# A change to a kernel

A Trainium2 kernel in raw Bass. Each change is traced through the code before it is run; then its result is given, and at the end why.

## The inputs

From the reference program:

~~~python
D_MODEL = 1024
BATCH = 1
SEQ = 128
DEPTH = 2
DEC_BATCH = 1
DEC_SEQ = 256
PAST_LEN = 128
GRID_W = 64
N_MIXERS = 2
N_HYENA_LAYERS = (DEPTH + 1) // 2
N_ATTN_LAYERS = DEPTH // 2
SHORT_CONV = 3
FILTER_HIDDEN = 64
N_BANDS = 16
POS_EMB_DIM = 1 + 2 * N_BANDS
DECAY_TARGET = 1e-2
FAST_DECAY_PCT = 0.3
SLOW_DECAY_PCT = 1.5
N_HEADS = 16
HEAD_DIM = D_MODEL // N_HEADS
WIN_ROWS = 8
WIN_COLS = 16
Q_BLOCK = 128
N_GROUPS = 4
EXPERTS_PER_GROUP = 4
N_EXPERTS = N_GROUPS * EXPERTS_PER_GROUP
TOP_K = 2
D_EXPERT = 512
DEEPNORM_ALPHA = (2 * DEPTH) ** 0.25
DEEPNORM_BETA = (8 * DEPTH) ** -0.25
LN_EPS = 1e-5
kernel_name = 'hybrid_hyena_natten_hmoe_diffusion_step'
~~~

The reference program's inputs, by name, type and shape:

~~~text
x_prompt: float32 [1, 128, 1024]
x_sample: float32 [1, 256, 1024]
cache_k: float32 [1, 1, 16, 128, 64]
cache_v: float32 [1, 1, 16, 128, 64]
c: float32 [1, 1024]
c_ctx: float32 [1024]
w_ada: float32 [2, 1024, 6144]
b_ada: float32 [2, 6144]
ln_g: float32 [2, 2, 1024]
ln_b: float32 [2, 2, 1024]
hy_w_in: float32 [1, 1024, 3072]
hy_b_in: float32 [1, 3072]
hy_conv_w: float32 [1, 3, 3072]
hy_conv_b: float32 [1, 3072]
hy_f_w1: float32 [1, 33, 64]
hy_f_b1: float32 [1, 64]
hy_f_w2: float32 [1, 64, 64]
hy_f_b2: float32 [1, 64]
hy_f_w3: float32 [1, 64, 2048]
hy_f_freq: float32 [1, 64]
hy_decay: float32 [1, 2048]
hy_d: float32 [1, 1024]
hy_w_out: float32 [1, 1024, 1024]
hy_b_out: float32 [1, 1024]
na_w_qkv: float32 [1, 1024, 3072]
na_b_qkv: float32 [1, 3072]
na_rpb: float32 [1, 16, 15, 31]
na_w_out: float32 [1, 1024, 1024]
na_b_out: float32 [1, 1024]
moe_w_group: float32 [2, 1024, 4]
moe_b_group: float32 [2, 4]
moe_w_expert: float32 [2, 1024, 16]
moe_b_expert: float32 [2, 16]
moe_w_up: float32 [2, 16, 1024, 1024]
moe_w_down: float32 [2, 16, 512, 1024]
~~~

## The kernel

This version passes the check below. Parts that the changes do not touch are left out, as marked.

~~~python
import math
from contextlib import ExitStack
import numpy as np
import concourse.bass as bass
from concourse import mybir
D = 1024
KT = D // 128
PROMPT, SAMPLE = 128, 256
TOK = PROMPT + SAMPLE
TT = TOK // 128
COND = [0, 1, 1]
DEPTH = 2
# ... lines 13 to 21 left out
FH, FEAT = 64, 33
ALPHA = (2 * DEPTH) ** 0.25
LN_EPS = 1e-5
PAD = TOK + 3
# ... lines 26 to 28 left out
RING = 6
SETS = 3
ADA_W, IN_W, OUT_W, QKV_W = 12, 6, 2, 6
MOE_W = 3 * EXPERTS
COND_SEG = [("cond0", 0, 0, 1), ("cond1", 0, 1, 1), ("cond2", 0, 2, 2),
# ... lines 34 to 36 left out
def place_weights():
    turn, last, loads = list(range(RING)), {}, {}
    at = 0
    for name, n in ([("cond0", 1), ("cond1", 1), ("cond2", 2)]
                    + [p for s in range(IN_W) for p in ((f"in_{s}", 1), (f"cond{3 + s}", COND_SEG[3 + s][3]))]
# ... lines 42 to 55 left out
            W_PREV.append(last.get(slot))
            last[slot] = len(W_SLOT) - 1
place_weights()
def ending(l):
    return [(f"out{l}_00", 1), (f"out{l}_01", 1), (f"out{l}_10", 1), (f"xf{l}_0", 2), (f"out{l}_11", 1), (f"logit{l}_0", 1), (f"tok{l}_0", 2),
            (f"out{l}_20", 1), (f"xf{l}_1", 2), (f"out{l}_21", 1), (f"logit{l}_1", 1), (f"tok{l}_1", 2),
# ... lines 62 to 70 stand in the diff
    G_AT[_name] = _at
    _at += _n
def bank_of(g):
    shift = 0
    for first, fixed, bank in (("out0_00", "xf0_2", 4), ("xm1_0", "xm1_0", 0), ("out1_00", "xf1_2", 4)):
        if g >= G_AT[first]:
            shift = bank - G_AT[fixed] % 8
    return (g + shift) % 8
def ada_row(n):
    return 0 if n == 0 else 2 * n - 1
def ada_col(n, count):
    return min(2 * n + 2, 2 * count - 1)
V_ADA, V_CC, V_CS, V_BQK = 0, 96, 104, 112
# ... lines 84 to 90 stand in the diff
MC_IOTA = MC_PREF + 4
MC_ROW = MC_IOTA + SLOT_TOK
MC_COLS = MC_ROW + 1
def shape_constants():
    def tables(L):
        w = 2 * np.pi * (np.arange(L) + 0.5) / (2 * L)
        a = np.outer(np.arange(L), w)
        return np.cos(a), np.sin(a)
# ... lines 99 to 101 left out
    cp, sp = tables(PROMPT)
    dft = np.concatenate([tiles(cs), tiles(ss), tiles(cs.T / SAMPLE), tiles(ss.T / SAMPLE),
                          cp, sp, cp.T / PROMPT, sp.T / PROMPT], axis=1).astype(np.float32)
    feats, ts = [], []
    for L in (PROMPT, SAMPLE):
        pos = np.arange(L, dtype=np.float32)[:, None]
        t = pos / np.float32(L - 1)
        bands = np.linspace(1e-4, 15, 16, dtype=np.float32)
        ang = np.float32(2.0 * math.pi / L) * pos * bands
        feats.append(np.concatenate([t, np.cos(ang), -np.sin(ang)], axis=-1))
        ts.append(t[:, 0])
    feat = np.concatenate(feats).T.astype(np.float32)
    cols = np.zeros((128, 8), np.float32)
    cols[:, 0:3] = -np.concatenate(ts).reshape(3, 128).T
    cols[:, 3:6] = 1.0
    cols[0, 3] = cols[0, 4] = 0.0
    moe = np.zeros((128, MC_COLS), np.float32)
    moe[:, MC_TRI:MC_TRI + 128] = np.triu(np.ones((128, 128)), 1)
    moe[:, MC_ONES:MC_ONES + 128] = 1.0
    moe[:, MC_PREF:MC_PREF + 4] = [4, 3, 2, 1]
    moe[:, MC_IOTA:MC_IOTA + SLOT_TOK] = np.arange(SLOT_TOK)
    moe[:, MC_ROW] = np.arange(128) % SLOT_TOK
    return {"k_dft": dft, "k_moe": moe}, feat, cols
def side_by_side(A, feat, cols):
    vectors = np.concatenate([A[n].reshape(-1, 128) for n in ("b_ada", "c_ctx", "c")]
# ... lines 127 to 138 stand in the diff
    start = np.clip(col - WIN_COLS // 2, 0, GRID_W - WIN_COLS)
    band = (col[None] >= start[:, None]) & (col[None] < start[:, None] + WIN_COLS)
    row = np.arange(ROWS)
    dr = row[None] - row[:, None] + WIN_ROWS - 1
    dc = np.clip(col[None] - col[:, None], 1 - WIN_COLS, WIN_COLS - 1) + WIN_COLS - 1
    table = np.concatenate([rpb.reshape(HEADS, -1), np.full((HEADS, 1), NEG, np.float32)], axis=1)
    where = dr[:, None, :, None] * (2 * WIN_COLS - 1) + dc[None, :, None, :]
    where = np.where(band[None, :, None, :], where, table.shape[1] - 1).reshape(2, 128, SAMPLE)
    laid = table[:, where].reshape(PAIRS, 2, 2, 128, SAMPLE).transpose(2, 0, 3, 1, 4)
    return np.ascontiguousarray(laid.reshape(2 * PAIRS, 128, 2, SAMPLE))
def build(nc, A, y_prompt, y_sample, new_k, new_v):
    f32, i32 = mybir.dt.float32, mybir.dt.int32
# ... lines 151 to 154 left out
    with ctx:
        origin = (nc.sbuf_base + 31) // 32 * 32
        def at(name, shape, offset, dt=f32):
            return nc.alloc_sbuf_tensor_at(name, shape, dt, offset=origin + offset)
        RA = RING * 16384
        RX0 = RA + 12288 + 12384
        RTOK = RX0 + 12384
        RK = RTOK + 12288
        RM = RK + 24576
        RS = RM + 15872
        ring = [at(f"ring{r}", [128, 4096], r * 16384) for r in range(RING)]
        ring += [at("ring6", [128, 4096], RA), at("ring7", [128, 4096], RA + 16384), at("ring8", [128, 4096], RK + 8192)]
        hT = at("hT", [128, KT, TOK], RA)
        hT0 = at("hT0", [128, KT, TOK], RTOK)
# ... lines 169 to 179 stand in the diff
        pos_all = at("pos_all", [128, 2, TOK], RK)
# ... lines 181 to 193 stand in the diff
        rows = at("rows", [128, 3, D], RK)
        rows_moe = at("rows_moe", [128, 3, D], RK + 8192)
        PT = at("PT", [128, 2, 2, 384], RK)
        bm = at("bm", [128, 3, 2, 384], RK + 6144)
        vctx = at("vctx", [128, D], RK + 15360)
        dft = at("dft", [128, DFT_COLS], RM)
        kctxT = at("kctxT", [128, KT, 128], RM)
        P = at("P", [128, 3, 2, 384], RM + 4096)
        nmax = at("nmax", [128, 48], RM + 13312)
        bv = at("bv", [128, D], RM + 8192)
        kst = at("kst", [128, D], RK + 20480)
        wr = at("wr", [128, KT, 20], RM)
# ... lines 206 to 245 left out
        skip = at("skip", [128, D], o); o += 8192
# ... lines 247 to 258 left out
        ps = [ctx.enter_context(nc.psum_tensor(f"bank{i}", [128, 512], f32)) for i in range(8)]
# ... lines 260 to 263 left out
        group_ready = sem("group_ready")
        evacuated = [sem(f"evacuated{b}") for b in range(8)]
        first_in, x_in, filt_in, rows_in, rows_moe_in, moe_in, att_in, dft_in = (
            sem(n) for n in ("first_in", "x_in", "filt_in", "rows_in", "rows_moe_in", "moe_in", "att_in", "dft_in"))
        scond_ready, mod_ready, scond_zero = sem("scond_ready"), sem("mod_ready"), sem("scond_zero")
        cond_sum_ready = sem("cond_sum_ready")
        marg_ready, mh_ready, decay_ready, taps_ready = (
            sem(n) for n in ("marg_ready", "mh_ready", "decay_ready", "taps_ready"))
        mlp_in, dabs_in, hdif_ready = sem("mlp_in"), sem("dabs_in"), sem("hdif_ready")
# ... lines 273 to 306 left out
        def wait_group(eng, g):
            eng.wait_ge(group_ready, g + 1)
# ... lines 309 to 314 left out
        def _(sp):
# ... lines 316 to 327 left out
            def wait_slot_free(i):
# ... lines 329 to 331 left out
                for l in range(DEPTH):
                    m = W_AT[f"moe{l}"]
                    if m <= j < m + MOE_W:
                        sp.wait_ge(expert_done[l], (j - m) // 3 + 1)
                        return
                sp.wait_ge(group_ready, last_group(j) + 1)
# ... lines 338 to 341 left out
            def load_biases():
                sp.wait_ge(ln_done, TT * 2)
                for m in range(2 * PAIRS):
                    if m >= 3:
                        sp.wait_ge(max_ready, 2 * (PAIRS + m - 2))
                    sp.dma_start(bm[:, m % 3, :, 0:SAMPLE], A["na_bias"][m]).then_inc(bias_in[m % 3], 16)
            def experts(l):
                up, down = A["moe_w_up"][l], A["moe_w_down"][l]
                first = W_AT[f"moe{l}"]
                def piece(i, src):
                    sp.dma_start(w_view(i, 4, 1024), src.rearrange("o (k p) n -> p (o k) n", p=128)
                                 ).then_inc(w_loaded[W_SLOT[i]], 16)
                def expert(e, i0):
                    for c in range(3):
                        src = (up[bass.ds(e, 1), c * 512:(c + 1) * 512, :] if c < 2 else down[bass.ds(e, 1), :, :])
# ... lines 357 to 363 left out
                sp.wait_ge(group_ready, G_AT[f"tok{l}_2"] + 2)
                sp.wait_ge(ln_done, TT * (2 * l + 1))
                expert(2, first + 6)
                with sp.Fori(1, EXPERTS // SETS) as p:
                    for n in range(SETS):
                        sp.wait_ge(expert_done[l], SETS * p + n - 2)
                        expert(SETS * p + n, first + 3 * n)
                sp.wait_ge(expert_done[l], EXPERTS - SETS)
                expert(EXPERTS - 1, first)
            def rows_after_experts(l):
                sp.wait_ge(expert_done[l], EXPERTS - 1)
                for src, r in ((A["ln_g"][l, 1], 1), (A["ln_b"][l, 1], 2)):
                    sp.dma_start(rows_moe[:, r, :], bass.AP(src.tensor, src.offset, [[0, 128], [1, D]])).then_inc(rows_moe_in, 16)
            def cond(k):
                seg, l, n0, count = COND_SEG[k]
                for n in range(count):
                    load(W_AT[seg] + n, A["w_ada"][l][:, (n0 + n) * 512:(n0 + n + 1) * 512], 8)
# ... lines 381 to 396 stand in the diff
            for s in range(OUT_W):
                load(W_AT["out0"] + s, A["hy_w_out"][0][:, s * 512:(s + 1) * 512], 8)
            experts(0)
            for s in range(QKV_W):
                if s == 3:
                    rows_after_experts(0)
                load(W_AT["qkv"] + s, A["na_w_qkv"][0][:, s * 512:(s + 1) * 512], 8)
            for s in range(OUT_W):
                load(W_AT["out1"] + s, A["na_w_out"][0][:, s * 512:(s + 1) * 512], 8)
            experts(1)
            rows_after_experts(1)
            for t in (1, 2, 0):
                if t == 0:
                    sp.wait_ge(pool_ln, 1)
                else:
                    sp.wait_ge(ln_done, 3 * TT + t)
                dst = y_prompt[0] if t == 0 else y_sample[0, (t - 1) * 128:t * 128, :]
                sp.dma_start(dst, x[:, t, :]).then_inc(y_out, 16)
            sp.wait_ge(y_out, 48)
        @block.gpsimd
        def _(pool):
            def row_to_all(dst, src, n):
                return pool.dma_start(dst, bass.AP(src.tensor, src.offset, [[0, 128], [1, n]]))
            for n in range(6):
                t, h = divmod(n, 2)
# ... lines 422 to 428 stand in the diff
                q, h = divmod(n, 2)
                hs = slice(h * 512, (h + 1) * 512)
                for r in range(1 + h):
                    pool.wait_ge(tmp_ready, 2 * n + r + 1)
                    nc.gpsimd.tensor_tensor(Y[:, q, r, hs], Y[:, q, r, hs], ytmp[n % 2][:, r, :], (ALU.subtract, ALU.add)[r]
                                            ).then_inc(Y_moved, 1)
            def load_rows(l, bias):
                row_to_all(rows[:, 0, :], bias, D).then_inc(rows_in, 16)
                row_to_all(rows[:, 1, :], A["ln_g"][l, 0], D).then_inc(rows_in, 16)
                row_to_all(rows[:, 2, :], A["ln_b"][l, 0], D).then_inc(rows_in, 16)
            def moe_side(l):
                S = moe_sems[l]
                pool.dma_start(wr[:, :, 0:4], A["moe_w_group"][l].rearrange("(k p) n -> p k n", p=128)).then_inc(moe_in, 16)
                pool.dma_start(wr[:, :, 4:20], A["moe_w_expert"][l].rearrange("(k p) n -> p k n", p=128)).then_inc(moe_in, 16)
                row_to_all(br[:, 0:4], A["moe_b_group"][l], 4).then_inc(moe_in, 16)
                row_to_all(br[:, 4:20], A["moe_b_expert"][l], 16).then_inc(moe_in, 16)
                pool.dma_start(mc[:], A["k_moe"]).then_inc(moe_in, 16)
# ... lines 446 to 451 left out
                with pool.Fori(0, total) as g:
                    pool.wait_ge(S["ysb_ready"], g + 1)
                    for c in range(2):
                        nc.gpsimd.tensor_tensor(yg[:, c, :], ysb[:], gate_s[:, c, :], ALU.mult).then_inc(S["yg_ready"], 1)
            pool.wait_ge(Y_ready, 3)
            load_rows(0, A["hy_b_out"])
            pool.wait_ge(group_ready, G_AT["inv"] + KT)
            moe_side(0)
            pool.wait_ge(ln_done, TT * 2)
            pool.dma_start(kctxT[:], A["cache_kT"].rearrange("(k p) t -> p k t", p=128)).then_inc(att_in, 16)
            pool.dma_start(vctx[:].rearrange("t (h d) -> t h d", d=DH),
                           A["cache_v"][0, 0].rearrange("h t d -> t h d")).then_inc(att_in, 16)
            row_to_all(bv[:], A["na_b_qkv"][:, 2 * D:3 * D], D).then_inc(att_in, 16)
# ... lines 465 to 474 left out
            def affine_last():
                pool.wait_ge(rows_moe_in, 64)
                pool.wait_ge(norm_done, 2 * TT * 3 + 2)
                nc.gpsimd.tensor_tensor(x[:, 0, :], x[:, 0, :], rows_moe[:, 1, :], ALU.mult).then_inc(affine_half, 1)
                pool.wait_ge(affine_half, 1)
                nc.gpsimd.tensor_tensor(x[:, 0, :], x[:, 0, :], rows_moe[:, 2, :], ALU.add).then_inc(pool_ln, 1)
            affine_last()
        @block.tensor
        def _(pe):
            def bank(g):
                if g >= 8:
                    wait_evacuated(pe, g - 8)
                return ps[bank_of(g)]
            def mm(out, lhsT, rhs, first=True, last=True):
                return nc.tensor.matmul(out, lhsT, rhs, start=first, stop=last)
            def cond(name, l, n0, count):
                for n in range(count + 1):
                    if n < count:
                        i = W_AT[name] + n
                        out = bank(G_AT[name] + ada_row(n))
                        wait_weights(pe, i)
                        w = w_view(i, 8, 512)
                        for k in range(KT):
                            q = slice(32 * (k % 4), 32 * (k % 4) + 32)
                            last = mm(out[q, :], scond[:, k, :], w[:, k, :], k < 4, k >= 4)
                        last.then_inc(group_ready, 1)
                    if n >= 1:
                        out = bank(G_AT[name] + ada_col(n - 1, count))
                        wait_evacuated(pe, G_AT[name] + ada_row(n - 1))
                        for f in range(4):
                            last = mm(out[:, 2 * f:2 * f + 2],
                                      arow_at[l][:, (n0 + n - 1) % 2, f * 128:(f + 1) * 128], cond_sum[:])
                        last.then_inc(group_ready, 1)
            def gates(name, l, first_col, conds=(0, 1)):
                for c in conds:
                    for h in range(2):
                        g = G_AT[name] + 2 * (c - conds[0]) + h
                        out = bank(g)
                        for j in range(4):
                            col = mod[l][:, first_col + 4 * h + j, c:c + 1]
                            last = mm(out[:, j * 128:(j + 1) * 128], col.to_broadcast([128, 128]), ident[:])
                        last.then_inc(group_ready, 1)
            def transpose_tiles(name, src, count):
                for j in range(count):
                    out = bank(G_AT[name] + j)
                    for t in range(TT):
                        last = nc.tensor.transpose(out[:, t * 128:(t + 1) * 128], src[:, t, j * 128:(j + 1) * 128], ident[:])
                    last.then_inc(group_ready, 1)
            def turn_tile(name, src, t):
                for h in range(2):
                    out = bank(G_AT[name] + h)
                    for j in range(4):
                        last = nc.tensor.transpose(out[:, j * 128:(j + 1) * 128], src(4 * h + j, t), ident[:])
                    last.then_inc(group_ready, 1)
            def x_block(j, t):
                return x[:, t, j * 128:(j + 1) * 128]
            def to_tokens(name, src):
                for t in range(TT):
                    for h in range(2):
                        out = bank(G_AT[name] + 2 * t + h)
                        for j in range(4):
                            last = nc.tensor.transpose(out[:, j * 128:(j + 1) * 128], src(4 * h + j, t), ident[:])
# ... lines 537 to 558 stand in the diff
            Si = dft[:, 1536:2048].rearrange("p (k f) -> p k f", k=2)
            Cp, Sp, Cpi, Spi = (dft[:, 2048 + 128 * q:2176 + 128 * q] for q in range(4))
            def spectrum_into(out, q, h, cos_src, sin_src):
                cs = slice(h * 512, (h + 1) * 512)
                for r, src in enumerate((cos_src, sin_src)):
                    if q == 0:
                        last = mm(out[r][:, :], (Cp, Sp)[r], src[:, 0, cs])
                    else:
                        for k in range(2):
# ... lines 568 to 585 stand in the diff
                wait_weights(pe, i)
                w = w_view(i, 8, 512)
                for f in range(4):
                    out = bank(G_AT[f"in_{s}"] + f)
# ... lines 590 to 595 stand in the diff
            wait_all_evacuated(pe, G_AT["dft0"])
            for n in range(6):
                out = [bank(G_AT[f"dft{n}"] + r) for r in range(2)]
                spectrum_into(out, n // 2, n % 2, tok, tok)
                if n % 2 == 1:
                    cond(*COND_SEG[9 + n // 2])
            pe.wait_ge(Y_ready, 3)
            pe.wait_ge(Y_moved, 9)
            for j in range(KT):
                out = bank(G_AT["inv"] + j)
                js = slice(j * 128, (j + 1) * 128)
                mm(out[:, 0:128], Y[:, 0, 0, js], Cpi, True, False)
                mm(out[:, 0:128], Y[:, 0, 1, js], Spi, False, True)
                n = 0
                for q in range(2):
                    for r in range(2):
                        last = mm(out[:, 128:TOK], Y[:, 1 + q, r, js], (Ci, Si)[r][:, q, :], n == 0, n == 3)
                        n += 1
                last.then_inc(group_ready, 1)
# ... lines 615 to 617 left out
            def project_out(l, src):
                def half(t, h):
# ... lines 620 to 622 left out
                    out = bank(G_AT[f"out{l}_{t}{h}"])
                    for k in range(KT):
                        last = mm(out[:, :], src[:, k, t * 128:(t + 1) * 128], w[:, k, :], k == 0, k == KT - 1)
                    last.then_inc(group_ready, 1)
                def turn(t):
                    for h in range(2):
# ... lines 629 to 632 left out
                        last.then_inc(group_ready, 1)
                def logits(t):
# ... lines 635 to 639 left out
                    last.then_inc(group_ready, 1)
# ... lines 641 to 662 left out
                last.then_inc(group_ready, 1)
# ... lines 664 to 666 left out
            def moe(l):
# ... lines 668 to 685 left out
                last.then_inc(group_ready, 1)
# ... lines 687 to 720 left out
                def expert(e, nb, base):
# ... lines 722 to 756 left out
                    mm(ps[0][0:2, 0:2], ident[:, 0:2], ident[:, 0:2]).then_inc(expert_done[l], 1)
# ... lines 758 to 798 left out
            for s in range(4):
# ... lines 800 to 802 left out
                for f in range(4):
# ... lines 804 to 806 left out
                    last.then_inc(group_ready, 1)
            for h in range(2):
# ... lines 809 to 811 left out
                for t in range(TT):
# ... lines 813 to 815 left out
                    last.then_inc(group_ready, 1)
            for h in range(2):
# ... lines 818 to 820 left out
                last.then_inc(group_ready, 1)
# ... lines 822 to 876 left out
        def _(act):
# ... lines 878 to 881 left out
            def cond(name, l, n0, count):
                for n in range(count + 1):
                    if n < count:
                        g = G_AT[name] + ada_row(n)
                        wait_group(act, g)
                        nc.scalar.activation(arow_at[l][:, (n0 + n) % 2, :], ps[bank_of(g)][:, :], ACT.Copy
                                             ).then_inc(evacuated[g % 8], 1)
                    if n >= 1:
                        g = G_AT[name] + ada_col(n - 1, count)
                        f = 4 * (n0 + n - 1)
                        wait_group(act, g)
                        nc.scalar.activation(mod[l][:, f:f + 4, :].rearrange("p f c -> p (f c)"), ps[bank_of(g)][:, 0:8],
                                             ACT.Copy).then_inc(evacuated[g % 8], 1)
# ... lines 895 to 901 stand in the diff
            act.wait_ge(marg_ready, 2)
            nc.scalar.activation(mh2[:], marg[:], ACT.Sin).then_inc(mh_ready, 1)
            decays(1)
            cond(*COND_SEG[1])
            decays(2)
            cond(*COND_SEG[2])
            def spectrum_sin(q):
                for h in range(2):
# ... lines 910 to 917 stand in the diff
                    wait_group(act, g)
                    for c, (a, b) in enumerate(((0, PROMPT), (PROMPT, TOK))):
                        last = nc.scalar.activation(dst[:, j, a:b], ps[bank_of(g)][:, a:b], ACT.Identity,
                                                    bias=mod[l][:, shift + j, c:c + 1], scale=mod[l][:, scale + j, c:c + 1])
# ... lines 922 to 930 stand in the diff
                wait_group(act, g)
                if n >= 2:
                    act.wait_ge(z_used, n - 1)
                for a, b, at_ in SEQ_AT:
# ... lines 935 to 940 stand in the diff
            act.wait_ge(u_ready, 1)
            for n in range(6):
                g = G_AT["ut"] + n
                wait_group(act, g)
                nc.scalar.activation(tok[:, n // 2, (n % 2) * 512:(n % 2 + 1) * 512], ps[bank_of(g)][:, :], ACT.Copy
                                     ).then_inc(evacuated[g % 8], 1)
            for k in (9, 10, 11):
                cond(*COND_SEG[k])
            def normalize(n, t):
# ... lines 950 to 954 left out
                spans = [(x[:, t, hs], hs) for hs in (slice(0, 512), slice(512, 1024))] if n % 2 == 0 else acc_spans(t)
# ... lines 956 to 959 left out
            def modulate_upper(name, l, shift, scale, t):
# ... lines 961 to 963 left out
                for j in range(4):
                    last = nc.scalar.activation(hT[:, 4 + j, t * 128:(t + 1) * 128], ps[bank_of(g)][:, j * 128:(j + 1) * 128], ACT.Identity,
# ... lines 966 to 973 left out
            def moe(l):
# ... lines 975 to 984 left out
                nc.scalar.activation(gate_s[:].rearrange("p c n -> p (c n)"), ps[bank_of(g)][:, :], ACT.Copy).then_inc(evacuated[g % 8], 1)
# ... lines 986 to 991 left out
                for k in range(2):
                    nc.scalar.activation(wk_all[:, k, :], ps[6 + k][:, 0:TOK], ACT.Copy).then_inc(spread_evac, 1)
# ... lines 994 to 998 left out
                nc.scalar.activation(pos_all[:, 1, :], ps[7][:, 0:TOK], ACT.Copy).then_inc(spread_evac, 1)
# ... lines 1000 to 1022 left out
            for j in range(KT):
                g = G_AT["qk"] + KT + j
                wait_group(act, g)
                nc.scalar.activation(kT[:, j, :], ps[bank_of(g)][:, 0:TOK], ACT.Identity,
                                     bias=VT[:, V_BQK + KT + j:V_BQK + KT + j + 1]).then_inc(evacuated[g % 8], 1)
# ... lines 1028 to 1031 left out
            for h in range(2):
                g = G_AT["kctx"] + h
                wait_group(act, g)
                nc.scalar.activation(kst[:, h * 512:(h + 1) * 512], ps[bank_of(g)][:, :], ACT.Copy).then_inc(evacuated[g % 8], 1)
# ... lines 1036 to 1067 left out
        def _(dve):
            v = nc.vector
            steps = [0]
            def link(ins):
                steps[0] += 1
                ins.then_inc(dve_step, 1)
                dve.wait_ge(dve_step, steps[0])
# ... lines 1075 to 1077 left out
            v.tensor_reduce(cond_sum[:], ident[:].rearrange("p (j m) -> p m j", m=32)[:, 0:2, :], AX, ALU.add
                            ).then_inc(cond_sum_ready, 1)
            def cond_done(l, first, to, seg):
                name, _, _, count = seg
                wait_all_evacuated(dve, G_AT[name] + 2 * count)
                link(v.tensor_tensor(mod[l][:, first:to, :], mod[l][:, first:to, :],
                                     VT[:, V_ADA + 48 * l + first:V_ADA + 48 * l + to].unsqueeze(2
                                     ).to_broadcast([128, to - first, 2]), ALU.add))
                for a in (8, 32):
                    if first <= a < to:
                        link(v.tensor_scalar_add(mod[l][:, a:a + 8, :], mod[l][:, a:a + 8, :], 1.0))
                        if (l, a) != (0, 8):
                            norm = 8 * (2 * l if a == 32 else 2 * l - 1)
                            ln_g, ln_b = (VT[:, at_ + norm:at_ + norm + 8].unsqueeze(2).to_broadcast([128, 8, 2]) for at_ in (V_LNG, V_LNB))
                            link(v.tensor_tensor(fold[:], mod[l][:, a:a + 8, :], ln_b, ALU.mult))
                            link(v.tensor_tensor(mod[l][:, a - 8:a, :], mod[l][:, a - 8:a, :], fold[:], ALU.add))
                            link(v.tensor_tensor(mod[l][:, a:a + 8, :], mod[l][:, a:a + 8, :], ln_g, ALU.mult))
            dve.wait_ge(mlp_in, 16)
            two_pi = 2.0 * math.pi
            c1 = float(np.float32(6.28125))
            c2 = float(np.round((two_pi - c1) * 2 ** 20) / 2 ** 20)
            c3 = float(np.float32(two_pi - c1 - c2))
            magic = float(1.5 * 2 ** 23)
# ... lines 1101 to 1114 stand in the diff
                                           ).then_inc(dabs_ready, 1)
            for t in range(TT):
                dve.wait_ge(decay_ready, t + 1)
                for h in range(2):
                    n = 2 * t + h
                    hs = slice(h * 512, (h + 1) * 512)
                    g = G_AT[f"filt{t}"] + 2 * h
                    if n >= 2:
                        dve.wait_ge(hdif_ready, n - 1)
                    for d in range(2):
                        wait_group(dve, g + d)
                        v.tensor_tensor(ftmp[n % 2][:, d, :], ps[bank_of(g + d)][:, :],
                                        decay[:, t, d * D + h * 512:d * D + (h + 1) * 512], ALU.mult
# ... lines 1128 to 1131 left out
                    link(v.scalar_tensor_tensor(out=hsum[:, t, hs], in0=ftmp[n % 2][:, 1, :], scalar=cols[:, 3 + t:4 + t],
                                                in1=ftmp[n % 2][:, 0, :], op0=ALU.mult, op1=ALU.add))
                v.memset(credit[:, 2:3], 0.0).then_inc(taps_ready, 1)
            dve.wait_ge(taps_ready, 3)
            def spectrum_cos(q):
                dve.wait_ge(dft_in, 32)
                for h in range(2):
                    g = G_AT[f"filtK{q}"] + 2 * h
# ... lines 1140 to 1146 stand in the diff
                for n in range(4):
                    g = G_AT[name] + n
                    wait_group(dve, g)
                    v.tensor_copy(gate[:, n // 2, (n % 2) * 512:(n % 2 + 1) * 512], ps[bank_of(g)][:, :]).then_inc(evacuated[g % 8], 1)
            def modulate_even(name, l, shift, scale, dst=hT):
                for j in range(0, KT, 2):
                    g = G_AT[name] + j
                    wait_group(dve, g)
                    for c, (a, b) in enumerate(((0, PROMPT), (PROMPT, TOK))):
                        last = v.tensor_scalar(dst[:, j, a:b], ps[bank_of(g)][:, a:b], mod[l][:, scale + j, c:c + 1],
                                               mod[l][:, shift + j, c:c + 1], ALU.mult, ALU.add)
# ... lines 1158 to 1171 stand in the diff
                link(v.scalar_tensor_tensor(out=a[:, 1:1 + W], in0=z[:, 0:W], scalar=tap[0], in1=a[:, 1:1 + W],
                                            op0=ALU.mult, op1=ALU.add))
                dst = (x0T[:, j, 1:1 + W], uT[:, j, 1:1 + W], a[:, 1:1 + W])[part]
# ... lines 1175 to 1180 stand in the diff
                        ins.then_inc(u_ready, 1)
                    else:
                        link(ins)
            for n in range(6):
                q, h = divmod(n, 2)
                hs = slice(h * 512, (h + 1) * 512)
                gc = G_AT[f"dft{n}"]
# ... lines 1188 to 1192 left out
                link(v.tensor_tensor(Y[:, q, 0, hs], uc[:, :], K[:, q, 0, hs], ALU.mult))
                v.tensor_tensor(ytmp[n % 2][:, 0, :], us[:, :], K[:, q, 1, hs], ALU.mult).then_inc(tmp_ready, 1)
                v.tensor_tensor(Y[:, q, 1, hs], uc[:, :], K[:, q, 1, hs], ALU.mult).then_inc(evacuated[gc % 8], 1)
                dve.wait_ge(evacuated[gc % 8], gc // 8 + 1)
                v.tensor_tensor(ytmp[n % 2][:, 1, :], us[:, :], K[:, q, 0, hs], ALU.mult).then_inc(evacuated[(gc + 1) % 8], 1)
                wait_evacuated(dve, gc + 1)
                if h == 0:
                    v.memset(credit[:, 5:6], 0.0).then_inc(tmp_ready, 1)
                    v.tensor_tensor(Y[:, q, 1, hs], Y[:, q, 1, hs], ytmp[n % 2][:, 1, :], ALU.add).then_inc(Y_ready, 1)
# ... lines 1202 to 1204 left out
            cond_done(0, 16, 48, COND_SEG[5])
            cond_done(1, 0, 48, COND_SEG[11])
            v.memset(credit[:, 4:5], 0.0).then_inc(mod_ready, 1)
            dve.wait_ge(mod_ready, 2)
            for j in range(KT):
# ... lines 1210 to 1215 left out
            def gates_b():
                for n in range(2):
                    g = G_AT["gm1b"] + n
                    wait_group(dve, g)
                    v.tensor_copy(gate[:, 1, n * 512:(n + 1) * 512], ps[bank_of(g)][:, :]).then_inc(evacuated[g % 8], 1)
# ... lines 1221 to 1230 left out
            def affine_b(t, r):
                v.tensor_tensor(x[:, t, :], x[:, t, :], r[:, 2, :], ALU.add).then_inc(ln_done, 1)
# ... lines 1233 to 1247 left out
            def residual(l):
                dve.wait_ge(rows_in, 48 * l + 48)
                if l == 0:
                    dve.wait_ge(x_in, 32)
# ... lines 1252 to 1259 left out
                def add_projection(t):
                    for h in range(OUT_W):
# ... lines 1262 to 1264 left out
                        v.tensor_tensor(tmp[:, h, :], ps[bank_of(g)][:, :], gate[:, COND[t], hs], ALU.mult).then_inc(evacuated[g % 8], 1)
# ... lines 1266 to 1286 left out
            def moe(l):
# ... lines 1288 to 1306 left out
                v.tensor_tensor(Msel[:, 0:TT, :], M12[:, 0:TT, :], M12[:, TT:2 * TT, :], ALU.add).then_inc(M_ready, 1)
# ... lines 1308 to 1316 left out
                v.tensor_tensor(wk[:, 1, :], wk[:, 0, :], ex[:, 12:15], ALU.mult).then_inc(wk_ready, 1)
# ... lines 1318 to 1326 left out
                v.scalar_tensor_tensor(out=pos[:], in0=nbase[:, 16:32].unsqueeze(1).to_broadcast([128, TT, 16]),
                                       scalar=float(SLOT_TOK), in1=rk, op0=ALU.mult, op1=ALU.add).then_inc(evacuated[g % 8], 1)
# ... lines 1329 to 1332 left out
                v.tensor_reduce(idxf[:].rearrange("p k t -> p (k t)"), t96[:], AX, ALU.add).then_inc(idx_ready, 1)
                dve.wait_ge(idx_ready, l + 1)
                def one_hot(n):
# ... lines 1336 to 1344 left out
                    v.tensor_tensor(hot[:], oh2[:, 0, :, :], oh2[:, 1, :, :], ALU.add).then_inc(S["oh_ready"], 1)
# ... lines 1346 to 1358 left out
                v.tensor_copy(pos_all[:, 0, :], ps[6][:, 0:TOK]).then_inc(spread_evac, 1)
# ... lines 1360 to 1362 left out
                with dve.Fori(0, total) as g:
                    one_hot(g + 2)
                    dve.wait_ge(S["sa_ready"], g + 1)
                    v.tensor_tensor(he[:], sa[:], ps[0][:, 128:256], ALU.mult).then_inc(S["he_ready"], 1)
# ... lines 1367 to 1370 left out
                    v.scalar_tensor_tensor(out=ohk[:], in0=pos_all[:, 0, :], scalar=srow[:], in1=wk_all[:, 0, :],
                                           op0=ALU.is_equal, op1=ALU.mult).then_inc(S["ohk_ready"], 1)
                    dve.wait_ge(S["combined"], g * 2 + 2)
                    v.scalar_tensor_tensor(out=ohT[:].rearrange("p t n -> p (t n)"), in0=pos_all[:, 1, :], scalar=srow[:],
                                           in1=wk_all[:, 1, :], op0=ALU.is_equal, op1=ALU.mult).then_inc(S["ohk_ready"], 1)
# ... lines 1376 to 1392 left out
            for n in range(2):
                g = G_AT["gm1a"] + n
                wait_group(dve, g)
                v.tensor_copy(gate[:, 0, n * 512:(n + 1) * 512], ps[bank_of(g)][:, :]).then_inc(evacuated[g % 8], 1)
# ... lines 1397 to 1402 left out
            for j in range(KT):
                g = G_AT["qk"] + j
                wait_group(dve, g)
                v.tensor_scalar(qT[:, j, :], ps[bank_of(g)][:, 0:TOK], VT[:, V_BQK + j:V_BQK + j + 1], DH ** -0.5,
                                ALU.add, ALU.mult).then_inc(evacuated[g % 8], 1)
            dve.wait_ge(att_in, 48)
            for n in range(6):
# ... lines 1410 to 1413 left out
                v.tensor_tensor(tok[:, t, hs], ps[bank_of(g)][:, :], bv[:, hs], ALU.add).then_inc(evacuated[g % 8], 1)
# ... lines 1415 to 1441 left out
            def heads_out(w):
                t, half = divmod(w, 2)
# ... lines 1444 to 1488 left out
~~~

## The check

Each version is built for the chip and then run in the instruction-level simulator with its race detector on. The run must end, and the outputs must be finite and agree with the reference within bounds. A version can fail by a data race, a semaphore race, a deadlock, NaN or inf, wrong values, a read of memory that it has not written, or a refusal by the build. The simulator fills memory that was never written with NaN and refuses most reads of bytes that still belong to an earlier tile.

## Change 1, to the kernel above

~~~diff
--- before.py
+++ after.py
@@ -62,9 +62,10 @@
             (f"gf{l}", 1), (f"xf{l}_2", 2), (f"logit{l}_2", 1), (f"tok{l}_2", 2), (f"rank{l}", 1)]
 G_AT = {}
 _at = 0
-for _name, _n in [("mlp0", 1), ("cond0", 2), ("mlp1", 1), ("cond1", 2), ("filt0", 4), ("filt1", 4), ("cond2", 4), ("filt2", 4),
-                  ("filtK0", 4), ("xm0", 8), ("filtK1", 4), ("filtK2", 4),
-                  *[p for s in range(IN_W) for p in ((f"in_{s}", 4), (f"cond{3 + s}", 2 * COND_SEG[3 + s][3]))],
+for _name, _n in [("mlp0", 1), ("mlp1", 1), ("cond0", 2), ("filt0", 4), ("cond1", 2), ("filt1", 4), ("cond2", 4), ("filt2", 4),
+                  ("xm0", 8),
+                  *[p for s in range(IN_W) for p in ((f"in_{s}", 4), *([(f"filtK{q}", 4) for q in range(3)] if s == 0 else []),
+                                                     (f"cond{3 + s}", 2 * COND_SEG[3 + s][3]))],
                   ("ut", 6), ("dft0", 2), ("dft1", 2), ("cond9", 2), ("dft2", 2), ("dft3", 2), ("cond10", 2),
                   ("dft4", 2), ("dft5", 2), ("cond11", 2), ("inv", 8), ("gm0", 4), *ending(0),
                   ("xm1_0", 2), ("xm1_1", 2), ("gm1a", 2), ("xm1_2", 2), ("gm1b", 2), ("qk", 16), ("v", 6), ("kctx", 2), *ending(1)]:
@@ -84,7 +85,7 @@
 V_BIN, V_CW, V_CB = 128, 152, 224
 V_LNG, V_LNB = 248, 280
 V_COLS = 312
-MLP_W1, MLP_W2, MLP_COL = TOK, TOK + FH, TOK + 2 * FH
+MLP_W1, MLP_W2, MLP_COL = TOK, TOK + FH, TOK + 3 * FH
 MLP_COLS = MLP_COL + 3
 DFT_COLS = 2560
 MC_TRI, MC_ONES, MC_PREF = 0, 128, 256
@@ -127,12 +128,13 @@
                              + [A["na_b_qkv"][0, 0:2 * D].reshape(-1, 128)]
                              + [A[n].reshape(-1, 128) for n in ("hy_b_in", "hy_conv_w", "hy_conv_b", "ln_g", "ln_b")])
     first = np.concatenate([vectors.T, np.eye(128, dtype=np.float32), cols], axis=1)
-    mlp = np.zeros((FH, MLP_COLS), np.float32)
+    mlp = np.zeros((128, MLP_COLS), np.float32)
     mlp[:FEAT, 0:TOK] = feat
     mlp[:FEAT, MLP_W1:MLP_W1 + FH] = A["hy_f_w1"][0]
-    mlp[:, MLP_W2:MLP_W2 + FH] = A["hy_f_w2"][0]
+    for half in range(2):
+        mlp[0:FH, MLP_W2 + half * FH:MLP_W2 + (half + 1) * FH] = A["hy_f_w2"][0]
     for i, n in enumerate(("hy_f_b1", "hy_f_b2", "hy_f_freq")):
-        mlp[:, MLP_COL + i] = A[n][0]
+        mlp[:, MLP_COL + i] = np.tile(A[n][0], 2)
     return {"k_first": np.ascontiguousarray(first, np.float32), "k_mlp": mlp}
 def neighbour_bias(rpb):
     col = np.arange(GRID_W)
@@ -169,11 +171,11 @@
         uT = at("uT", [128, KT, PAD], RA + 12288)
         hsum = at("hsum", [128, 3, D], RA)
         hdif = at("hdif", [128, 3, D], RA + 12288)
-        mlp = at("mlp", [FH, MLP_COLS], RA)
+        mlp = at("mlp", [128, MLP_COLS], RA)
         feat, fw1 = mlp[0:FEAT, 0:TOK], mlp[0:FEAT, MLP_W1:MLP_W1 + FH]
-        fw2, fcol = mlp[:, MLP_W2:MLP_W2 + FH], mlp[:, MLP_COL:MLP_COL + 3]
-        marg = at("marg", [FH, TOK], RA + 2560)
-        mrnd = at("mrnd", [FH, TOK], RA + 4096)
+        fw2, fcol = mlp[0:FH, MLP_W2:MLP_W2 + 2 * FH], mlp[:, MLP_COL:MLP_COL + 3]
+        marg = at("marg", [128, TOK], RA + 2560)
+        mrnd = at("mrnd", [128, TOK], RA + 4096)
         mh1 = at("mh1", [FH, TOK], RA + 5632)
         Y = at("Y", [128, 3, 2, D], RA)
         kT = at("kT", [128, KT, TOK], RA + 12288)
@@ -181,13 +183,13 @@
         wk_all = at("wk_all", [128, 2, TOK], RK + 3072)
         x0T = at("x0T", [128, KT, PAD], RX0)
         dabs = at("dabs", [128, 2 * D], RX0)
-        mh2 = at("mh2", [FH, TOK], RX0 + 8192)
+        mh2 = at("mh2", [128, TOK], RX0 + 8192)
         qT = at("qT", [128, KT, TOK], RX0)
         tok = at("tok", [128, TT, D], RTOK)
-        fw3 = at("fw3", [FH, 2 * D], RTOK)
+        fw3 = at("fw3", [128, D], RTOK)
         ftmp = [at("ftmp0", [128, 2, 512], RTOK + 8192), at("ftmp1", [128, 2, 512], RM + 10240)]
-        zt = at("zt", [128, 2, PAD + 1], RA)
-        acc = at("acc", [128, 2, PAD + 1], RA + 2 * (PAD + 1) * 4)
+        zt = at("zt", [128, 2, PAD + 1], RM + 10240)
+        acc = at("acc", [128, PAD + 1], RM + 10240 + 2 * (PAD + 1) * 4)
         yT = at("yT", [128, KT, TOK], RK + 12288)
         decay = at("decay", [128, 3, 2 * D], RK)
         K = at("K", [128, 3, 2, D], RK)
@@ -381,16 +383,17 @@
             sp.dma_start(first[:], A["k_first"]).then_inc(first_in, 16)
             sp.dma_start(mlp[:], A["k_mlp"]).then_inc(mlp_in, 16)
             sp.dma_start(dabs[:], bass.AP(A["hy_decay"].tensor, A["hy_decay"].offset, [[0, 128], [1, 2 * D]])).then_inc(dabs_in, 16)
+            sp.dma_start(fw3[:], A["hy_f_w3"][0].rearrange("f (d n) -> d f n", d=2)).then_inc(filt_in, 16)
             cond(0)
-            sp.dma_start(fw3[:], A["hy_f_w3"][0]).then_inc(filt_in, 16)
             cond(1)
             cond(2)
-            sp.dma_start(dft[:], A["k_dft"]).then_inc(dft_in, 16)
-            sp.dma_start(skip[:], bass.AP(A["hy_d"].tensor, A["hy_d"].offset, [[0, 128], [1, D]])).then_inc(dft_in, 16)
             sp.dma_start(x[:, 0, :], A["x_prompt"][0]).then_inc(x_in, 16)
             sp.dma_start(x[:, 1:3, :], A["x_sample"][0].rearrange("(t p) d -> p t d", p=128)).then_inc(x_in, 16)
             for s in range(IN_W):
                 load(W_AT[f"in_{s}"], A["hy_w_in"][0][:, s * 512:(s + 1) * 512], 8)
+                if s == 0:
+                    sp.dma_start(dft[:], A["k_dft"]).then_inc(dft_in, 16)
+                    sp.dma_start(skip[:], bass.AP(A["hy_d"].tensor, A["hy_d"].offset, [[0, 128], [1, D]])).then_inc(dft_in, 16)
                 cond(3 + s)
             for k in (9, 10, 11):
                 cond(k)
@@ -422,7 +425,8 @@
                 pool.wait_ge(ftmp_ready, 2 * n + 2)
                 nc.gpsimd.tensor_tensor(hdif[:, t, h * 512:(h + 1) * 512], ftmp[n % 2][:, 0, :], ftmp[n % 2][:, 1, :], ALU.subtract
                                         ).then_inc(hdif_ready, 1)
-            pool.wait_ge(group_ready, G_AT["filtK2"] + 4)
+            pool.wait_ge(taps_ready, 3)
+            pool.wait_ge(hdif_ready, 6)
             nc.gpsimd.memset(zt[:], 0.0).then_inc(guards_ready, 1)
             nc.gpsimd.memset(acc[:], 0.0).then_inc(guards_ready, 1)
             for n in range(6):
@@ -537,22 +541,22 @@
                         last.then_inc(group_ready, 1)
             pe.wait_ge(mlp_in, 16)
             mm(bank(G_AT["mlp0"])[0:FH, 0:TOK], fw1, feat).then_inc(group_ready, 1)
+            pe.wait_ge(mh_ready, 1)
+            mm(bank(G_AT["mlp1"])[:, 0:TOK], fw2, mh1[:]).then_inc(group_ready, 1)
             pe.wait_ge(first_in, 16)
             pe.wait_ge(scond_ready, 1)
             pe.wait_ge(cond_sum_ready, 1)
             cond(*COND_SEG[0])
-            pe.wait_ge(mh_ready, 1)
-            mm(bank(G_AT["mlp1"])[0:FH, 0:TOK], fw2, mh1[:]).then_inc(group_ready, 1)
-            cond(*COND_SEG[1])
             pe.wait_ge(mh_ready, 2)
             pe.wait_ge(filt_in, 16)
             for t in range(TT):
                 for h in range(2):
                     for d in range(2):
-                        mm(bank(G_AT[f"filt{t}"] + 2 * h + d)[:, :], mh2[:, t * 128:(t + 1) * 128],
-                           fw3[:, d * D + h * 512:d * D + (h + 1) * 512]).then_inc(group_ready, 1)
-                if t == 1:
-                    cond(*COND_SEG[2])
+                        f = slice(d * FH, (d + 1) * FH)
+                        mm(bank(G_AT[f"filt{t}"] + 2 * h + d)[:, :], mh2[f, t * 128:(t + 1) * 128],
+                           fw3[f, h * 512:(h + 1) * 512]).then_inc(group_ready, 1)
+                if t < 2:
+                    cond(*COND_SEG[1 + t])
             Cs = dft[:, 0:512].rearrange("p (k f) -> p k f", k=2)
             Ss = dft[:, 512:1024].rearrange("p (k f) -> p k f", k=2)
             Ci = dft[:, 1024:1536].rearrange("p (k f) -> p k f", k=2)
@@ -568,18 +572,10 @@
                             last = mm(out[r][:, :], (Cs, Ss)[r][:, k, (q - 1) * 128:q * 128], src[:, 1 + k, cs],
                                       k == 0, k == 1)
                     last.then_inc(group_ready, 1)
-            pe.wait_ge(dft_in, 32)
-            for q in range(3):
-                pe.wait_ge(taps_ready, 1 if q == 0 else 3)
-                pe.wait_ge(hdif_ready, 2 if q == 0 else 6)
-                for h in range(2):
-                    out = [bank(G_AT[f"filtK{q}"] + 2 * h + r) for r in range(2)]
-                    spectrum_into(out, q, h, hsum, hdif)
-                if q == 0:
-                    pe.wait_ge(x_in, 32)
-                    pe.wait_ge(taps_ready, 3)
-                    pe.wait_ge(hdif_ready, 6)
-                    transpose_tiles("xm0", x, KT)
+            pe.wait_ge(x_in, 32)
+            pe.wait_ge(taps_ready, 3)
+            pe.wait_ge(hdif_ready, 6)
+            transpose_tiles("xm0", x, KT)
             wait_all_evacuated(pe, G_AT["xm0"] + KT)
             for s in range(IN_W):
                 i = W_AT[f"in_{s}"]
@@ -590,6 +586,12 @@
                     for k in range(KT):
                         last = mm(out[:, 0:TOK], w[:, k, f * 128:(f + 1) * 128], hT0[:, k, :], k == 0, k == KT - 1)
                     last.then_inc(group_ready, 1)
+                if s == 0:
+                    pe.wait_ge(dft_in, 32)
+                    for q in range(3):
+                        for h in range(2):
+                            out = [bank(G_AT[f"filtK{q}"] + 2 * h + r) for r in range(2)]
+                            spectrum_into(out, q, h, hsum, hdif)
                 cond(*COND_SEG[3 + s])
             pe.wait_ge(u_ready, 1)
             to_tokens("ut", lambda j, t: uT[:, j, TILE_AT[t]:TILE_AT[t] + 128])
@@ -895,7 +897,7 @@
             def decays(t):
                 nc.scalar.activation(decay[:, t, :], dabs[:], ACT.Exp, scale=cols[:, t:t + 1]).then_inc(decay_ready, 1)
             act.wait_ge(marg_ready, 1)
-            nc.scalar.activation(mh1[:], marg[:], ACT.Sin).then_inc(mh_ready, 1)
+            nc.scalar.activation(mh1[:], marg[0:FH, :], ACT.Sin).then_inc(mh_ready, 1)
             act.wait_ge(dabs_ready, 1)
             decays(0)
             cond(*COND_SEG[0])
@@ -910,8 +912,6 @@
                     g = G_AT[f"filtK{q}"] + 2 * h + 1
                     wait_group(act, g)
                     nc.scalar.activation(K[:, q, 1, h * 512:(h + 1) * 512], ps[bank_of(g)][:, :], ACT.Copy).then_inc(evacuated[g % 8], 1)
-            act.wait_ge(taps_ready, 1)
-            spectrum_sin(0)
             def modulate_odd(name, l, shift, scale, dst=hT):
                 for j in range(1, KT, 2):
                     g = G_AT[name] + j
@@ -922,9 +922,6 @@
                     last.then_inc(evacuated[g % 8], 1)
             act.wait_ge(mod_ready, 1)
             modulate_odd("xm0", 0, 0, 8, hT0)
-            act.wait_ge(taps_ready, 3)
-            spectrum_sin(1)
-            spectrum_sin(2)
             act.wait_ge(guards_ready, 2)
             for n in range(24):
                 g = G_AT[f"in_{n // 4}"] + n % 4
@@ -935,6 +932,10 @@
                     last = nc.scalar.activation(zt[:, n % 2, at_:at_ + b - a], ps[bank_of(g)][:, a:b], ACT.Identity,
                                                 bias=VT[:, V_BIN + n:V_BIN + n + 1])
                 last.then_inc(evacuated[g % 8], 1)
+                if n == 3:
+                    act.wait_ge(taps_ready, 3)
+                    for q in range(3):
+                        spectrum_sin(q)
                 if n % 4 == 3:
                     cond(*COND_SEG[3 + n // 4])
             act.wait_ge(z_used, 24)
@@ -1101,14 +1102,16 @@
             for n in range(2):
                 g = G_AT[f"mlp{n}"]
                 wait_group(dve, g)
-                v.tensor_scalar(marg[:], ps[bank_of(g)][0:FH, 0:TOK], fcol[:, n:n + 1], fcol[:, 2:3], ALU.add, ALU.mult
+                p = slice(0, FH * (n + 1))
+                arg, rnd = marg[p, :], mrnd[p, :]
+                v.tensor_scalar(arg, ps[bank_of(g)][p, 0:TOK], fcol[p, n:n + 1], fcol[p, 2:3], ALU.add, ALU.mult
                                 ).then_inc(evacuated[g % 8], 1)
                 wait_evacuated(dve, g)
-                link(v.tensor_scalar(mrnd[:], marg[:], 1.0 / two_pi, magic, ALU.mult, ALU.add))
-                link(v.tensor_scalar_add(mrnd[:], mrnd[:], -magic))
+                link(v.tensor_scalar(rnd, arg, 1.0 / two_pi, magic, ALU.mult, ALU.add))
+                link(v.tensor_scalar_add(rnd, rnd, -magic))
                 for c in (c1, c2, c3):
-                    link(v.scalar_tensor_tensor(out=marg[:], in0=mrnd[:], scalar=-c, in1=marg[:], op0=ALU.mult, op1=ALU.add))
-                v.tensor_scalar(marg[:], marg[:], 3.1415925, -3.1415925, ALU.min, ALU.max).then_inc(marg_ready, 1)
+                    link(v.scalar_tensor_tensor(out=arg, in0=rnd, scalar=-c, in1=arg, op0=ALU.mult, op1=ALU.add))
+                v.tensor_scalar(arg, arg, 3.1415925, -3.1415925, ALU.min, ALU.max).then_inc(marg_ready, 1)
                 if n == 0:
                     dve.wait_ge(dabs_in, 16)
                     v.scalar_tensor_tensor(out=dabs[:], in0=dabs[:], scalar=-1.0, in1=dabs[:], op0=ALU.mult, op1=ALU.max
@@ -1140,7 +1143,6 @@
                     hs = slice(h * 512, (h + 1) * 512)
                     wait_group(dve, g)
                     v.tensor_tensor(K[:, q, 0, hs], ps[bank_of(g)][:, :], skip[:, hs], ALU.add).then_inc(evacuated[g % 8], 1)
-            spectrum_cos(0)
             cond_done(0, 0, 16, COND_SEG[2])
             v.memset(credit[:, 3:4], 0.0).then_inc(mod_ready, 1)
             def gates(name):
@@ -1158,14 +1160,12 @@
                     last.then_inc(evacuated[g % 8], 1)
             dve.wait_ge(mod_ready, 1)
             modulate_even("xm0", 0, 0, 8, hT0)
-            spectrum_cos(1)
-            spectrum_cos(2)
             dve.wait_ge(guards_ready, 2)
             for n in range(24):
                 g = G_AT[f"in_{n // 4}"] + n % 4
                 part, j = divmod(n, KT)
                 wait_evacuated(dve, g)
-                z, a = zt[:, n % 2, :], acc[:, n % 2, :]
+                z, a = zt[:, n % 2, :], acc[:]
                 W = PAD - 2
                 tap = [VT[:, V_CW + 24 * i + n:V_CW + 24 * i + n + 1] for i in range(3)]
                 link(v.tensor_scalar(a[:, 1:1 + W], z[:, 1:1 + W], tap[1], VT[:, V_CB + n:V_CB + n + 1], ALU.mult, ALU.add))
@@ -1175,6 +1175,10 @@
                 v.scalar_tensor_tensor(out=dst, in0=z[:, 2:2 + W], scalar=tap[2], in1=a[:, 1:1 + W],
                                        op0=ALU.mult, op1=ALU.add).then_inc(z_used, 1)
                 dve.wait_ge(z_used, n + 1)
+                if n == 3:
+                    for q in range(3):
+                        spectrum_cos(q)
+                    wait_group(dve, G_AT["filtK2"] + 3)
                 if part == 2:
                     ins = v.tensor_tensor(uT[:, j, 1:1 + W], uT[:, j, 1:1 + W], a[:, 1:1 + W], ALU.mult)
                     if j == KT - 1:
~~~

### Trace

1. Hunks in order.
- `G_AT`: mlp1 before cond0, cond1 after filt0, filtK0..2 after in_0.
- `MLP_COL` moves to TOK + 3*FH; `k_mlp` becomes 128 rows, with w2 and the columns duplicated.
- Layout: mlp, marg, mrnd and mh2 have 128 partitions; fw3 is [128, 1024]; zt moves to RM+10240, with one acc behind it.
- SP: fw3 is loaded earlier and split; dft and skip are loaded after in_0.
- Pool: the guard memsets wait on `taps_ready` and `hdif_ready`.
- PE, ACT, DVE: the new group order, the paired filter halves, and all spectra after in_0.

2. Group numbers against PE issue order. The table gives mlp0 0, mlp1 1, cond0 2-3, filt0 4-7, cond1 8-9, filt1 10-13, cond2 14-17, filt2 18-21, xm0 22-29, in_0 30-33, filtK0 34-37, filtK1 38-41, filtK2 42-45, cond3 from 46. PE issues mlp0, mlp1, cond0, filt0, cond1, filt1, cond2, filt2, xm0, in_0, filtK0..2, cond3. The loop's `if t < 2: cond(*COND_SEG[1 + t])` agrees. The old list up to and including in_0 held 46 groups; the new one up to and including filtK2 also holds 46, so cond3 and everything later keep their numbers and banks.

3. MLP columns and bytes. W2 spans columns 448..575 and `MLP_COL` is 576, so nothing overlaps. 579 columns take 2316 bytes, below marg at RA+2560; marg ends at 4096, mrnd at 5632, mh1 at 7168. For mlp1, `fw2` is [64,128] and mh1 [64,384], giving a 128x384 output whose two halves are equal. fcol has 128 rows from `np.tile(..., 2)`, so biases and frequency are duplicated too.

4. Does the second DVE pass read unwritten upper rows of marg or mrnd? With n=1, `p` is 0:128; `arg` is written first from PSUM, then `rnd` from `arg`. No stale row is read. Does that pass overwrite marg while ACT computes mh1? DVE waits for the mlp1 group, and PE issued it after `pe.wait_ge(mh_ready, 1)`. That orders them.

5. Split filter weights. `rearrange("f (d n) -> d f n", d=2)` puts d=0 on partitions 0-63 and d=1 on 64-127. The destination is [128,1024] and the source 2x64x1024: equal counts and the same row order, but different dimension splits. The Trainium skill's DMA page chooses the engine count from each side's own slowest dimension (2 and 128 here, so k=2), which treats the sides separately. No printed line shows whether the builder insists on equal shapes; this remains a small risk.

6. `mh2[f, ...]` and `fw3[f, ...]` both start at partition 0 or both at 64, each K=64. Start 64 is a legal row-tile position. Could two row tiles write one PSUM bank at once, which the Trainium skill's PSUM page calls a collision? d=0 and d=1 are consecutive groups in different banks (filt0: 4 and 5), and a bank returns only after `wait_evacuated(pe, g - 8)`. They stay apart.

7. Startup cycle hunt. mlp0 feeds DVE, then ACT's mh1, then mlp1. cond0's column group needs ACT's row evacuation; ACT first waits for `dabs_ready`, which DVE increments in its n=0 pass, before waiting for mlp1. PE then waits for `mh_ready` 2: ACT finishes cond0, whose groups are already issued, sees `marg_ready` 2 and runs mh2. filt0 takes groups 4-7. cond1 (8,9) needs mlp0 and mlp1 evacuated, done. filt1 (10) needs cond0's evacuation; 12 needs filt0 group 4 from DVE, which needs `decay_ready` 1, already given. cond2 (14) needs 6, and filt2 (18) needs 10; DVE gets `decay_ready` 2 before ACT's cond1 and 3 before its cond2. The chain advances.

8. Where does hsum land relative to the MLP data? It overwrites RA after the filt0 groups; those follow mlp0 and mlp1 on PE, whose matmuls complete in order, and `mh_ready` 2 precedes them. ACT has finished marg. hT0 at RTOK overwrites fw3 and ftmp0, but xm0 is issued after `taps_ready` 3 and `hdif_ready` 6, and after every filt matmul. ACT and DVE write hT0 only on xm0's groups.

9. zt takes 2*388*4 = 3104 bytes from RM+10240 and acc 1552, ending at RM+14896, below RS at RM+15872. dft ends exactly at RM+10240. The region covers ftmp1: its DVE readers are closed by `pool.wait_ge(taps_ready, 3)`, which follows each linked hsum, and its Pool readers by `pool.wait_ge(hdif_ready, 6)`. Both memsets count in `guards_ready`, which ACT and DVE await at 2. bv at RM+8192 comes much later, after `ln_done`.

10. Is one acc enough? For parts 0 and 1 the last read of `a` is closed by `dve.wait_ge(z_used, n + 1)`. For part 2 the product into uT reads `a`, followed by `link(ins)`, or is the last trip. No trip overwrites a live acc. zt still alternates: ACT at n=2 waits for `z_used` 1, and at n=23 for 22.

11. The spectra. PE reads hsum and hdif after its waits of 3 and 6, still standing before xm0, and dft after `dft_in` 32. uT shares hdif's bytes at RA+12288; its first write is trip n=8, and at n=3 DVE executes `wait_group(dve, G_AT["filtK2"] + 3)`. x0T, written from n=0, covers dabs and mh2: ACT's dabs reads were seen by `decay_ready` 3, and PE's mh2 reads by the filt groups. K overlays decay: DVE has finished its own reads, and ACT waits for `taps_ready` 3 at n=3.

12. Does the middle block? filtK1 (38) needs in_0's group 30 evacuated by ACT, whose trips 2 and 3 need only `z_used` 1 and 2 from DVE. filtK2 (42, 43) needs 34 from DVE and 35 from ACT; both reach their spectrum blocks after trip 3. ACT then runs cond3, matching PE. DVE's trip 4 waits for ACT's in_1 evacuation, which PE supplies after cond3. It drains.

13. Other waits. `cond_done` for cond2 covers groups below 18, all available by then. SP issues dft after in_0 with complete counts of 32; the bodies of `last_group` and `load` are left out, but the weight order is unchanged. The removed `taps_ready` 1 waits are superseded by the waits for 3.

14. The riskiest new access is uT over hdif, closed by the wait for filtK2's last group at n=3; the differently split fw3 DMA is the remaining build doubt. No printed line leads to a race, a cycle or a wrong value. The forecast is a pass.

Verdict before the run: it passes the check (chance of passing: 83 in 100).

### Result

The version passed the check. It also gave the right result on a Trainium2 chip.

## Why change 1 passed

A near version deadlocked:

~~~text
DeadlockException: Deadlock detected!
simulate(): machine quiescent with 22 timeline(s) still parked — deadlock:
  core 0 I-176: parked on SemWait { wait: SyncWait { sync_type: semaphore, id: 111, ant_name: Some("group_ready"), wait_mode: sem_ge_imm, wait_value: Some(47), wait_reg: None }, receive_overhead_ns: 0 }
  core 0 I-479: parked on SemWait { wait: SyncWait { sync_type: semaphore, id: 139, ant_name: Some("tmp_ready"), wait_mode: sem_ge_imm, wait_value: Some(1), wait_reg: None }, receive_overhead_ns: 35 }
[cut]
~~~

From that version to this one:

~~~diff
--- before.py
+++ after.py
@@ -1167,8 +1167,4 @@
                 wait_evacuated(dve, g)
                 z, a = zt[:, n % 2, :], acc[:]
-                if n == 4:
-                    for q in range(3):
-                        spectrum_cos(q)
-                    wait_group(dve, G_AT["filtK2"] + 3)
                 W = PAD - 2
                 tap = [VT[:, V_CW + 24 * i + n:V_CW + 24 * i + n + 1] for i in range(3)]
@@ -1180,4 +1176,8 @@
                                        op0=ALU.mult, op1=ALU.add).then_inc(z_used, 1)
                 dve.wait_ge(z_used, n + 1)
+                if n == 3:
+                    for q in range(3):
+                        spectrum_cos(q)
+                    wait_group(dve, G_AT["filtK2"] + 3)
                 if part == 2:
                     ins = v.tensor_tensor(uT[:, j, 1:1 + W], uT[:, j, 1:1 + W], a[:, 1:1 + W], ALU.mult)
~~~

The tightest place is the step from in_0 to in_1, where PE, ACT and DVE must meet. The table puts filtK0 at groups 34-37, filtK1 at 38-41 and filtK2 at 42-45. Banks return through `wait_evacuated(pe, g - 8)`, so filtK2's group 42 needs group 34, which only DVE's `spectrum_cos(0)` evacuates.

In this version DVE runs the spectra after `dve.wait_ge(z_used, n + 1)` under `if n == 3:`, before trip 4 asks for anything from in_1. ACT's matching block also stands at `n == 3`.

The near version put the DVE block at `n == 4`, behind `wait_evacuated(dve, g)` for in_1's first group. That evacuation is ACT's trip 4. ACT is held in `spectrum_sin(2)` for group 43, and PE at `bank` for group 42, waiting for DVE. The cycle closes.

The message fits: `group_ready` cannot pass 42, and I-176 waits for 47, the count after cond3's first group, 46. I-176 is likely SP's wait for a weight slot. I-479 on `tmp_ready` 1 is Pool, waiting for DVE's later product. The message does not name the cycle itself; it is derived from the code, as is the rule that an evacuation must not stand behind a wait needing a PE group issued after the one that reuses its bank.

The trace in hindsight. Step 12 decided it: it takes filtK2's need of 34 from DVE and 35 from ACT, and notes that "DVE's trip 4 waits for ACT's in_1 evacuation", with the spectrum blocks placed after trip 3. That is exactly the order the near version broke. Step 14 names uT over hdif as the riskiest access; its closing line is real.

The pass settles step 5's doubt about the differently split `fw3` DMA, at the build and in the chip's result, and the chip result also bears out the row tiles of step 6. Step 13 rested in part on the left-out bodies of `last_group` and `load`.

To carry over. When bank evacuations are moved into another engine's loop, check that each one stands before the first wait whose producer PE issues after the group that reuses that bank; one trip later can close a cycle.
